# A change to a kernel

A Trainium2 kernel in raw Bass. Each change is traced through the code before it is run; then its result is given, and at the end why.

## The inputs

From the reference program:

~~~python
D_MODEL = 1024
BATCH = 1
SEQ = 1024
DEPTH = 1
DEC_BATCH = 1
DEC_SEQ = 64
PAST_LEN = 256
CHUNK = 64
Q_BLOCK = 128
N_HEADS = 8
HEAD_DIM = 64
ATTN_WIDTH = N_HEADS * HEAD_DIM
N_IDX_HEADS = 8
IDX_DIM = 64
TOPK_MAX = 256
GMLP_GROUPS = 4
GMLP_GROUP_DIM = 128
GMLP_WIDTH = GMLP_GROUPS * GMLP_GROUP_DIM
GMLP_CHUNK = 128
MIX_WIDTH = ATTN_WIDTH + GMLP_WIDTH
IN_SIZES = (ATTN_WIDTH, ATTN_WIDTH, ATTN_WIDTH, N_IDX_HEADS * IDX_DIM, IDX_DIM, N_IDX_HEADS, GMLP_WIDTH, GMLP_WIDTH)
IN_WIDTH = sum(IN_SIZES)
N_MEM = 256
MEM_HEADS = 4
MEM_HEAD_DIM = 128
MEM_WIDTH = MEM_HEADS * MEM_HEAD_DIM
D_FF = 4 * D_MODEL
EPS = 1e-6
LN_EPS = 1e-5
kernel_name = "hybrid_dsa_gmlp_stream_step"
_drawn_inputs = setup_inputs
def setup_inputs(seed: int = 0) -> dict:
    key = jax.random.key(seed)
    ks = jax.random.split(key, 32)
    f32 = jnp.float32
    nrm = lambda k, shape, scale: (jax.random.normal(k, shape, f32) * scale)
    gain = lambda k, shape: 1.0 + 0.01 * jax.random.normal(k, shape, f32)
    return {
        "x_prompt": nrm(ks[0], (BATCH, SEQ, D_MODEL), 1.0),
        "x_sample": nrm(ks[1], (DEC_BATCH, DEC_SEQ, D_MODEL), 1.0),
        "cache_attn_k": nrm(ks[2], (DEPTH, DEC_BATCH, PAST_LEN, N_HEADS, HEAD_DIM), 1.0),
        "cache_attn_v": nrm(ks[3], (DEPTH, DEC_BATCH, PAST_LEN, N_HEADS, HEAD_DIM), 1.0),
        "cache_idx_k": nrm(ks[4], (DEPTH, DEC_BATCH, PAST_LEN, IDX_DIM), 1.0),
        "cache_mem_k": nrm(ks[5], (DEPTH, DEC_BATCH, N_MEM, MEM_HEADS, MEM_HEAD_DIM), 1.0),
        "cache_mem_v": nrm(ks[6], (DEPTH, DEC_BATCH, N_MEM, MEM_HEADS, MEM_HEAD_DIM), 1.0),
        "mem_prompt": nrm(ks[7], (BATCH, N_MEM, D_MODEL), 1.0),
        "g_mix_pre": gain(ks[8], (DEPTH, D_MODEL)),
        "w_in": nrm(ks[9], (DEPTH, D_MODEL, IN_WIDTH), D_MODEL ** -0.5),
        "ln_gmlp_g": gain(ks[10], (DEPTH, GMLP_WIDTH)),
        "ln_gmlp_b": nrm(ks[11], (DEPTH, GMLP_WIDTH), 0.02),
        "w_s": nrm(ks[12], (DEPTH, GMLP_GROUPS, GMLP_CHUNK, GMLP_CHUNK), GMLP_CHUNK ** -0.5),
        "b_s": nrm(ks[13], (DEPTH, GMLP_GROUPS, GMLP_CHUNK), 0.1),
        "w_o": nrm(ks[14], (DEPTH, MIX_WIDTH, D_MODEL), MIX_WIDTH ** -0.5),
        "g_mix_post": gain(ks[15], (DEPTH, D_MODEL)),
        "g_mem_kv": gain(ks[16], (DEPTH, D_MODEL)),
        "w_mk": nrm(ks[17], (DEPTH, D_MODEL, MEM_WIDTH), D_MODEL ** -0.5),
        "w_mv": nrm(ks[18], (DEPTH, D_MODEL, MEM_WIDTH), D_MODEL ** -0.5),
        "g_mem_pre": gain(ks[19], (DEPTH, D_MODEL)),
        "w_mq": nrm(ks[20], (DEPTH, D_MODEL, MEM_WIDTH), D_MODEL ** -0.5),
        "w_mo": nrm(ks[21], (DEPTH, MEM_WIDTH, D_MODEL), MEM_WIDTH ** -0.5),
        "g_mem_post": gain(ks[22], (DEPTH, D_MODEL)),
        "g_ffn_pre": gain(ks[23], (DEPTH, D_MODEL)),
        "w1": nrm(ks[24], (DEPTH, D_MODEL, D_FF), D_MODEL ** -0.5),
        "w2": nrm(ks[25], (DEPTH, D_FF, D_MODEL), D_FF ** -0.5),
        "g_ffn_post": gain(ks[26], (DEPTH, D_MODEL)),
    }
def setup_inputs(seed=0):
    import zlib
    import numpy as np
    out = dict(_drawn_inputs(seed))
    spreads = {}
    factors = {'ln_gmlp_g': 5.442,
     'ln_gmlp_b': 2.755,
     'g_mix_post': 7.839,
     'g_mem_kv': 5.705,
     'g_mem_pre': 8.0,
     'g_mem_post': 8.0,
     'g_ffn_pre': 8.0,
     'g_ffn_post': 8.0}
    for name, (base, spread) in spreads.items():
        noise = np.random.default_rng([zlib.crc32(name.encode()), seed]).standard_normal(out[name].shape)
        drawn = base * np.exp(spread * noise) if base else spread * noise
        out[name] = jnp.asarray(drawn.astype(out[name].dtype))
    for name, factor in factors.items():
        out[name] = (out[name] * factor).astype(out[name].dtype)
    return out
~~~

## The kernel

This version passes the check below. Parts that the changes do not touch are left out, as marked.

~~~python
import concourse.bass as bass
from concourse import mybir
from contextlib import ExitStack
F32 = mybir.dt.float32
F32R = mybir.dt.float32r
BF16 = mybir.dt.bfloat16
I32 = mybir.dt.int32
ALU = mybir.AluOpType
ACT = mybir.ActivationFunctionType
AX = mybir.AxisListType
P = 128
D = 1024
KD = D // P
SEQ, DEC, PAST = 1024, 64, 256
T = SEQ + DEC
NP = SEQ // P
NT = NP + 1
# ... lines 18 to 22 left out
DFF = 4 * D
CHUNK = 64
# ... lines 25 to 34 left out
LIM = [P * (i + 1) for i in range(NP)] + [SKEYS]
MOFF = [sum(LIM[:i]) for i in range(NT)]
# ... lines 37 to 40 left out
W = 1024
AHEAD = 4
def rows_of(t):
    return DEC if t == NP else P
def tok(t):
    return slice(t * P, t * P + rows_of(t))
class Memory:
    def __init__(self, nc, at):
        self.nc, self.at = nc, at
    def put(self, name, shape, dtype=F32):
        size = mybir.dt.size(dtype)
        for n in shape[1:]:
            size *= n
        t = self.nc.alloc_sbuf_tensor_at(name, shape, dtype, offset=self.at)
        self.at = (self.at + size + 31) // 32 * 32
        return t
class Core:
    pass
class WeightStream:
    def __init__(self, c):
        self.loaded = [c.sem(f"w_loaded{i}") for i in range(2)]
        self.hi_done, self.lo_done, self.used = c.sem("w_hi_done"), c.sem("w_lo_done"), c.sem("w_used")
        self.first = 0
    def place(self, m, tag, slots=4):
# ... lines 65 to 70 stand in the diff
            sync.wait_ge(self.hi_done, g + off - 1)
            sync.wait_ge(self.lo_done, g + off - 1)
        dst = self.raw[:, g % 2, :]
        if len(src.shape) == 3:
            k, w = src.shape[1], src.shape[2]
            dst = self.raw[:, g % 2, 0:k * w].rearrange("p (k n) -> p k n", k=k)
        sync.dma_start(dst, src).then_inc(self.loaded[g % 2], 16)
    def split_hi(self, act, n, slot, used=None, off=0, width=W):
        g = self.first + n
        act.wait_ge(self.loaded[g % 2], off * 8 + 16 * (g // 2 + 1))
        if used is not None:
            act.wait_ge(self.used, self.first + used + off)
        act.activation(self.hi[:, slot, 0:width], self.raw[:, g % 2, 0:width], ACT.Copy).then_inc(self.hi_done, 1)
    def split_lo(self, pool, n, slot, off=0, width=W):
        g = self.first + n
        pool.wait_ge(self.hi_done, g + 1 + off)
        pool.tensor_tensor(self.lo[:, slot, 0:width], self.raw[:, g % 2, 0:width],
                           self.hi[:, slot, 0:width].bitcast(F32), ALU.subtract).then_inc(self.lo_done, 1)
    def split_both(self, pool, n, slot):
        g = self.first + n
        pool.wait_ge(self.loaded[g % 2], 16 * (g // 2 + 1))
        pool.tensor_copy(self.hi[:, slot, :], self.raw[:, g % 2, :]).then_inc(self.hi_done, 1)
        self.split_lo(pool, n, slot)
    def wait(self, pe, n, off=0):
        pe.wait_ge(self.hi_done, self.first + n + 1 + off)
        pe.wait_ge(self.lo_done, self.first + n + 1 + off)
    def wait_used(self, eng, n, off=0):
# ... lines 98 to 108 stand in the diff
    for k in range(len(xh)):
        for n, (x, w) in enumerate(((xh, wh), (xl, wh), (xh, wl))):
            last = pe.matmul(out, x[k], w[k], start=(k == 0 and n == 0), stop=(k == len(xh) - 1 and n == 2))
    return last
def by_features(w, o=0, n=4):
    return [w.rearrange("(k p) n -> p k n", p=P)[:, :, o + j * P:o + (j + 1) * P] for j in range(n)]
def by_rows(w, o=0):
    return [w.rearrange("(k p) n -> p k n", p=P)[:, 2 * q:2 * q + 2, o:o + 512] for q in range(4)]
def three_banks(ps, rows, bank, dst):
    yield ps[rows, bank:bank + 2, 0:384], dst[:, 0:768].rearrange("p (b n) -> p b n", b=2)
    yield ps[rows, bank + 2, 0:320], dst[:, 768:1088]
def halves(cols):
    return [cols] if cols <= 512 else [cols // 2] * 2
def norm_inputs(c, m):
    nc, ps = c.nc, c.ps
    XBUFS = 4
    xin = m.put("n_xin", [P, XBUFS, D])
    xn = m.put("n_xn", [P, 2, D])
    sq = m.put("n_sq", [P, D])
    g = m.put("n_g", [P, 2, D])
# ... lines 129 to 136 left out
    tr_done, hi_done, lo_done = sem("n_tr_done"), sem("n_hi_done"), sem("n_lo_done")
    ahead_at = [2, 4, 6, 8]
    assert len(ahead_at) == AHEAD
    def src(t):
        if t < NP:
            return c.x_prompt[0, tok(t), :]
# ... lines 143 to 145 left out
    def dst(hi, t):
        if t < NT:
            return (c.hth if hi else c.htl)[:, :, tok(t)]
        return (c.mth if hi else c.mtl)[:, :, (t - NT) * P:(t - NT + 1) * P]
    def pt(t):
        return ps[:, 2 * (t % 2):2 * (t % 2) + 2, :].rearrange("p b (k q) -> p (b k) q", q=P)
    with nc.Block() as block:
        @block.sync
        def _(sync):
            for t in range(N):
# ... lines 156 to 159 left out
                if t in ahead_at:
                    n = ahead_at.index(t)
                    c.w.load(sync, n, by_features(c.w_in[0], C_IQ)[n])
# ... lines 163 to 166 left out
        def _(pool):
# ... lines 168 to 172 left out
            for t in range(N):
                r = rows(t)
                pool.wait_ge(sq_done, t + 1)
                pool.tensor_scalar(ms[0:r, t:t + 1], ss[0:r, t:t + 1], 1.0 / D, EPS, ALU.mult, ALU.add).then_inc(ms_done, 1)
                pool.wait_ge(ms_done, t + 1)
                pool.tensor_tensor(rs[0:r, t:t + 1], ms[0:r, t:t + 1], c.neg_half[0:r, 0:1], ALU.pow).then_inc(rs_done, 1)
                if t - 2 in ahead_at:
                    c.w.split_lo(pool, ahead_at.index(t - 2), ahead_at.index(t - 2))
        @block.scalar
        def _(act):
# ... lines 183 to 190 left out
            for t in range(N):
# ... lines 192 to 194 left out
                act.activation(dst(True, t), pt(t)[:, :, 0:rows(t)], ACT.Copy).then_inc(hi_done, 1)
                if t in ahead_at:
                    c.w.split_hi(act, ahead_at.index(t), ahead_at.index(t))
        @block.vector
        def _(dve):
# ... lines 200 to 210 left out
            for t in range(N):
                if t + 1 < N:
                    scale(t + 1)
                dve.wait_ge(hi_done, t + 1)
                dve.tensor_tensor(dst(False, t), pt(t)[:, :, 0:rows(t)], dst(True, t).bitcast(F32),
                                  ALU.subtract).then_inc(lo_done, 1)
        @block.tensor
        def _(pe):
            pe.wait_ge(c.const_done, 3)
            for t in range(N):
                r = rows(t)
                pe.wait_ge(xn_done, t + 1)
                if t >= 2:
                    pe.wait_ge(lo_done, t - 1)
# ... lines 225 to 227 left out
def index_scores(c, m):
    nc, ps, sem = c.nc, c.ps, c.sem
# ... lines 230 to 241 left out
    tiles = by_features(c.w_in[0], C_IQ) + [c.w_in[0].rearrange("(k p) n -> p k n", p=P)[:, :, C_IK:C_IK + IKW]] + by_rows(c.w_mk[0]) + by_rows(c.w_mv[0])
    widths = [W] * 4 + [KD * IKW] + [W] * 8
# ... lines 244 to 246 left out
    with nc.Block() as block:
        @block.sync
        def _(sync):
            sync.dma_start(cik[:], c.cache_idx_k[0, 0].rearrange("(b p) e -> p b e", p=P)).then_inc(cache_in, 16)
            for n in range(AHEAD, NW):
                c.w.load(sync, n, tiles[n])
# ... lines 253 to 259 left out
            for n, tile in enumerate(by_features(c.w_in[0], C_Q)):
                c.w.load(sync, NW + n, tile)
# ... lines 262 to 265 left out
        def _(pool):
            for n in range(AHEAD, NW):
                c.w.split_lo(pool, n, n % 4, width=widths[n])
            c.w.wait_used(pool, NW)
            for n in range(AHEAD):
                c.w.split_both(pool, NW + n, n)
        @block.scalar
        def _(act):
            def split(n):
                c.w.split_hi(act, n, n % 4, n - 3 if n >= 4 else None, width=widths[n])
# ... lines 276 to 308 left out
            for u, (i, h) in enumerate(units):
# ... lines 310 to 320 left out
        def _(dve):
            for j in range(4):
                for hh in range(2):
                    r, o = slice(64 * hh, 64 * hh + 64), slice(64 - 64 * hh, 128 - 64 * hh)
                    hi = list(three_banks(ps, r, 3 * (j % 2), iq[r, 2 * j + hh, :]))
                    lo = list(three_banks(ps, r, 3 * (j % 2), iq[o, 2 * j + hh, :]))
                    for q in range(2):
                        dve.wait_ge(iq_hi, 4 * j + 2 * hh + q + 1)
                        dve.tensor_tensor(lo[q][1], hi[q][0], hi[q][1].bitcast(F32), ALU.subtract).then_inc(iq_lo, 1)
# ... lines 330 to 337 left out
            for u, (i, h) in enumerate(units):
# ... lines 339 to 350 left out
        def _(pe):
            for j in range(4):
# ... lines 353 to 355 left out
                gemm_features(c, pe, j, 3 * (j % 2)).then_inc(c.w.used, 1)
# ... lines 357 to 362 left out
            gemm_features(c, pe, 0, 0, IKW).then_inc(c.w.used, 1)
            def mkv_product(u):
# ... lines 365 to 370 left out
                slot = [(5 + 4 * out + k // 2) % 4 for k in range(KD)]
                cols = [slice(512 * (k % 2), 512 * (k % 2) + 512) for k in range(KD)]
                ms_ = slice(mt * P, (mt + 1) * P)
                last = gemm_tokens(pe, ps[:, 6 + u % 2, :], [c.mth[:, k, ms_] for k in range(KD)], [c.mtl[:, k, ms_] for k in range(KD)],
                            [c.w.hi[:, slot[k], cols[k]] for k in range(KD)], [c.w.lo[:, slot[k], cols[k]] for k in range(KD)])
                last.then_inc(mkv_mm if mt == 0 else c.w.used, 1 if mt == 0 else 4)
# ... lines 377 to 388 left out
            for u, (i, h) in enumerate(units):
# ... lines 390 to 393 left out
                for b, n in enumerate(halves(LIM[i])):
                    for q, keys in enumerate((ikh, ikl)):
                        last = pe.matmul(ps[0:r, 2 * (u % 3) + b, 0:n], iq[:, h, tok(i)], keys[:, k0 + b * n:k0 + b * n + n],
# ... lines 397 to 402 left out
def project_select(c, m, scratch):
    nc, ps, sem = c.nc, c.ps, c.sem
# ... lines 405 to 410 left out
    early = Memory(nc, scratch.at)
# ... lines 412 to 417 left out
    assert early.at <= scratch.at
# ... lines 419 to 428 left out
    tiles = [t for o in (C_Q, C_K, C_ZU) for t in by_features(c.w_in[0], o)] + [t for o in (C_V, C_ZV) for t in by_rows(c.w_in[0], o)]
# ... lines 430 to 435 left out
    def store_to(kind, t):
# ... lines 437 to 439 left out
        return (o[0][0, 0, tok(t)] if t < NP else o[1][0, 0]).rearrange("t h d -> t (h d)")
    with nc.Block() as block:
        @block.sync
        def _(sync):
            sync.dma_start(wsn, c.w_s[0].rearrange("g i j -> i g j")).then_inc(ws_in, 16)
            sync.dma_start(stage[:, 0:2, :], c.cache_attn_k[0, 0].rearrange("(b p) h d -> p b (h d)", p=P)).then_inc(cache_in, 16)
# ... lines 446 to 452 stand in the diff
                    store_range = range(0, NT)
                elif n == NW - 1:
                    store_range = range(NT, len(nat))
                else:
# ... lines 457 to 470 left out
        def _(pool):
            for n in range(AHEAD, NW):
                if n == AHEAD:
# ... lines 474 to 476 left out
                c.w.split_lo(pool, n, n % 4)
# ... lines 478 to 498 left out
        def _(act):
# ... lines 500 to 511 left out
            for j, i in enumerate(SEL):
# ... lines 513 to 519 left out
            for n in range(12):
                feature_tile(n)
                c.w.split_hi(act, n + 4, n % 4, n + 1)
            act.wait_ge(wtr_done, 1)
            act.activation(wst[:].rearrange("p g i -> p (g i)"), ps[:, WS_BANK, :], ACT.Copy).then_inc(wst_done, 1)
            for e, (kind, t) in enumerate(nat):
                if kind == "k":
                    for n in {0: (16, ), 1: (17, ), 2: (18, ), 3: (19, )}.get(t, ()):
                        c.w.split_hi(act, n, n % 4, 16)
# ... lines 529 to 546 left out
        def _(pe):
            evac = [0]
            for n in range(12):
# ... lines 550 to 559 left out
                gemm_features(c, pe, n % 4, 3 * (n % 2)).then_inc(c.w.used, 1)
# ... lines 561 to 574 left out
            for e, (kind, t) in enumerate(nat):
# ... lines 576 to 586 left out
                first = 12 if kind == "v" else 16
                if t == 0:
                    for q in range(4):
                        c.w.wait(pe, first + q)
                last = gemm_tokens(pe, ps[0:r, 6 + e % 2, :], [c.hth[:, k, tok(t)] for k in range(KD)], [c.htl[:, k, tok(t)] for k in range(KD)],
                                   [c.w.hi[:, k // 2, 512 * (k % 2):512 * (k % 2) + 512] for k in range(KD)],
                                   [c.w.lo[:, k // 2, 512 * (k % 2):512 * (k % 2) + 512] for k in range(KD)])
                if (kind, t) == ("v", NP):
                    last.then_inc(c.w.used, 4)
# ... lines 596 to 603 left out
            pe.sem_inc(c.w.used, 4)
        @block.vector
        def _(dve):
# ... lines 607 to 611 left out
            for i in reversed(range(NP)):
                late = c.mask[0:CHUNK, MOFF[i] + LIM[i] - CHUNK:MOFF[i] + LIM[i]]
                if i in SEL:
                    dve.memset(late, LEAST).then_inc(init_done, 1)
                else:
# ... lines 617 to 619 left out
                    dve.memset(late, MASKED).then_inc(init_done, 1)
# ... lines 621 to 652 left out
            for first, end in ((1, HIGH), (HIGH, 32)):
                with dve.Fori(first, end) as i:
# ... lines 655 to 658 left out
                if end == HIGH:
                    dve.sem_inc(high_used, 1)
# ... lines 661 to 680 left out
            for t in range(NT):
# ... lines 682 to 686 left out
                u = c.cat[:, NG:2 * NG, tok(t)]
                dve.tensor_tensor(u, s, u, ALU.mult).then_inc(gated, 1)
    c.w.end(NW)
class Loop:
    def __init__(self, sem, per, base=32):
        self.sem, self.per, self.base = sem, per, base
    def wait(self, eng, p, n):
        eng.wait_ge(self.sem, p * self.per + (self.base + n))
class Stacks:
    def __init__(self, c, m, gate):
        self.c, self.gate = c, gate
        self.kh = m.put("h_kh", [P, 2, KEYS], F32R)
        self.kl = m.put("h_kl", [P, 2, KEYS], F32R)
        self.qs = m.put("h_qs", [P, 2, T], F32R)
        self.hi, self.lo = (Loop(c.sem("h_stack_" + n), 6) for n in ("hi", "lo"))
# ... lines 702 to 706 left out
    def make_hi(self, p, hh, n, copy):
        k, q, r, o = self.parts(p, hh)
        if n < 2:
            copy(self.kh[64 * n:64 * n + 64, hh, :], k).then_inc(self.hi.sem, 1)
        else:
            copy(self.qs[r, hh, :], q).then_inc(self.hi.sem, 1)
    def make_lo(self, pool, p, hh, n):
        k, q, r, o = self.parts(p, hh)
        if n < 2:
            pool.tensor_tensor(self.kl[64 * n:64 * n + 64, hh, :], k, self.kh[r, hh, :].bitcast(F32), ALU.subtract).then_inc(self.lo.sem, 1)
        else:
            pool.tensor_tensor(self.qs[o, hh, :], q, self.qs[r, hh, :].bitcast(F32), ALU.subtract).then_inc(self.lo.sem, 1)
    def make_his(self, pool, p, hh):
        for n in range(3):
            self.hi.wait(pool, p, 3 * hh + n)
            pool.sem_inc(self.gate, 1)
            self.make_hi(p, hh, n, pool.tensor_copy)
    def make_los(self, pool, p, hh):
        for n in range(3):
            self.hi.wait(pool, p, 3 * hh + 3)
            self.lo.wait(pool, p, 3 * hh + n)
            pool.sem_inc(self.gate, 1)
            self.make_lo(pool, p, hh, n)
def attend_heads(c, m):
    nc, ps, sem = c.nc, c.ps, c.sem
    pts_out, gate = (sem("h_" + n) for n in ("pts_out", "gate"))
    stacks = Stacks(c, m, gate)
    kh, kl, qs, stack_hi, stack_lo = stacks.kh, stacks.kl, stacks.qs, stacks.hi, stacks.lo
# ... lines 735 to 755 left out
    with nc.Block() as block:
        @block.sync
        def _(sync):
            for s in loops:
                sync.sem_inc(s.sem, s.base)
            with sync.Fori(0, NG) as p:
# ... lines 762 to 767 left out
                sync.dma_start(c.w.raw[:, 1, :], c.w_o[0, bass.ds(p * P, P), :]).then_inc(wo_in.sem, 16)
        @block.scalar
        def _(act):
            def leave(p, u):
                hh, i = u // NT, u % NT
                pv_done.wait(act, p, OUTS * (hh - 1) + i // 2 + 1)
                for n, blocks in enumerate(groups[i]):
# ... lines 775 to 778 left out
                    if i < NP:
                        act.activation(pt[:, blocks[0]:blocks[0] + k, tok(i)], ps[:, b, 0:k * P].rearrange("p (k q) -> p k q", k=k), ACT.Copy).then_inc(tr_out.sem, 1)
# ... lines 781 to 792 left out
            with act.Fori(0, NG) as p:
                for u in range(U + 4):
                    if 1 <= u <= 3:
                        if u == 1:
                            qk_done.wait(act, p, 0)
                            act.sem_inc(gate, 1)
# ... lines 799 to 801 left out
                    for hh in range(2):
                        for x, tile in enumerate((3, 7, 8)):
# ... lines 804 to 813 left out
        def _(pool):
            def split(p):
                tile = bass.ds(p, 1)
                raw = c.w.raw[:, 1:2, :]
                wo_in.wait(pool, p, 16)
                stack_lo.wait(pool, p, 6)
                pool.sem_inc(gate, 1)
                pool.tensor_copy(c.w.hi[:, tile, :], raw).then_inc(wo_hi.sem, 1)
                wo_hi.wait(pool, p, 1)
                pool.sem_inc(gate, 1)
                pool.tensor_tensor(c.w.lo[:, tile, :], raw, c.w.hi[:, tile, :].bitcast(F32), ALU.subtract).then_inc(wo_lo.sem, 1)
# ... lines 825 to 834 left out
        def _(dve):
# ... lines 836 to 838 left out
            with dve.Fori(0, NG) as p:
                for u in range(U + 1):
                    if u < U:
# ... lines 842 to 847 left out
                        dve.sem_inc(gate, 1)
# ... lines 849 to 863 left out
        def _(pe):
            def transposes(p, u):
# ... lines 866 to 868 left out
                for n, blocks in enumerate(groups[i]):
                    q = turn(u) + n
                    tr_out.wait(pe, p, q - 1)
                    if i == NP:
                        pe.sem_inc(gate, 1)
                    for x, j in enumerate(blocks):
# ... lines 875 to 894 left out
            with pe.Fori(0, NG) as p:
                for u in range(U + 3):
                    if u < U:
# ... lines 898 to 906 left out
                        for b, n in enumerate(halves(LIM[i])):
                            for q, keys in enumerate((kh, kl)):
                                last = pe.matmul(ps[0:r, 2 * (u % 2) + b, 0:n], qs[:, hh, tok(i)], keys[:, hh, k0 + b * n:k0 + b * n + n],
                                                 start=(q == 0), stop=(q == 1))
                        last.then_inc(qk_done.sem, 1)
                    if u >= 3 and ((u - 3) % NT % 2 == 1 or (u - 3) % NT == NP):
                        output(p, u - 3)
# ... lines 914 to 923 stand in the diff
        self.ss, self.ms, self.rs = (m.put(tag + n, [P, 2 * NT + 2]) for n in ("_ss", "_ms", "_rs"))
        if g_pre is not None:
            self.xn = m.put(tag + "_xn", [P, D])
        self.x_in = [sem(tag + f"_x_in{i}") for i in range(2)]
        self.stored = [sem(tag + f"_stored{i}") for i in range(2)]
        self.g_in, self.sq_done, self.ms_done, self.rs_done = (sem(tag + n) for n in ("_g_in", "_sq_done", "_ms_done", "_rs_done"))
        self.normed, self.added, self.xn_done, self.tr_done, self.hi_done, self.lo_done = (
            sem(tag + n) for n in ("_normed", "_added", "_xn_done", "_tr_done", "_hi_done", "_lo_done"))
    def order(self, t, of_x):
        if self.g_pre is None:
# ... lines 934 to 937 left out
    def load_gains(self, sync):
        sync.dma_start(self.g[:, 0, :], self.g_post.partition_broadcast(P)).then_inc(self.g_in, 16)
        if self.g_pre is not None:
            sync.dma_start(self.g[:, 1, :], self.g_pre.partition_broadcast(P)).then_inc(self.g_in, 16)
    def load(self, sync, t):
        if t >= 2:
            sync.wait_ge(self.added, t - 1)
        sync.dma_start(self.x[0:rows_of(t), t % 2, :], self.x_src(t)).then_inc(self.x_in[t % 2], 16)
    def store(self, sync, t):
        sync.wait_ge(self.added, t + 1)
        sync.dma_start(self.x_dst(t), self.new[0:rows_of(t), t % 2, :]).then_inc(self.stored[t % 2], 16)
# ... lines 949 to 951 left out
    def square(self, act, t, of_x):
# ... lines 953 to 955 left out
        if of_x:
            act.wait_ge(self.added, t + 1)
        act.activation(self.junk[0:r, :].rearrange("p (b n) -> p b n", b=2), self.new[0:r, t % 2, :].rearrange("p (b n) -> p b n", b=2) if of_x else self.y(t),
                       ACT.Square, accum_out=self.ss[0:r, n:n + 1]).then_inc(self.sq_done, 1)
    def rstd(self, pool, t, of_x):
        r, n = rows_of(t), self.order(t, of_x)
        pool.wait_ge(self.sq_done, n + 1)
        pool.tensor_scalar(self.ms[0:r, n:n + 1], self.ss[0:r, n:n + 1], 1.0 / D, EPS, ALU.mult, ALU.add).then_inc(self.ms_done, 1)
        pool.wait_ge(self.ms_done, n + 1)
        pool.tensor_tensor(self.rs[0:r, n:n + 1], self.ms[0:r, n:n + 1], self.c.neg_half[0:r, 0:1], ALU.pow).then_inc(self.rs_done, 1)
    def add(self, dve, t):
        r, n = rows_of(t), self.order(t, False)
        if t == 0:
            dve.wait_ge(self.g_in, 16 if self.g_pre is None else 32)
        dve.wait_ge(self.rs_done, n + 1)
        if t >= 2:
            dve.wait_ge(self.stored[t % 2], 16 * (t // 2))
            if self.g_pre is not None:
                dve.wait_ge(self.xn_done, t - 1)
# ... lines 975 to 981 stand in the diff
        eng.wait_ge(self.normed, t + 1)
        eng.wait_ge(self.x_in[t % 2], 16 * (t // 2 + 1))
        eng.tensor_tensor(self.new[0:r, t % 2, :], self.new[0:r, t % 2, :], self.x[0:r, t % 2, :], ALU.add).then_inc(self.added, 1)
    def norm(self, dve, t):
# ... lines 986 to 991 left out
    def psum(self, t):
        b = self.trans_bank(t)
        return self.c.ps[:, b:b + 2, :].rearrange("p b (k q) -> p (b k) q", q=P)
    def transposes(self, pe, t):
        r = rows_of(t)
        pe.wait_ge(self.xn_done, t + 1)
        if t >= 1:
            pe.wait_ge(self.lo_done, t)
# ... lines 1000 to 1002 left out
    def hi(self, act, t):
        act.wait_ge(self.tr_done, t + 1)
        act.activation(self.c.hth[:, :, tok(t)], self.psum(t)[:, :, 0:rows_of(t)], ACT.Copy).then_inc(self.hi_done, 1)
    def lo(self, dve, t):
        dve.wait_ge(self.hi_done, t + 1)
        dve.tensor_tensor(self.c.htl[:, :, tok(t)], self.psum(t)[:, :, 0:rows_of(t)], self.c.hth[:, :, tok(t)].bitcast(F32),
                          ALU.subtract).then_inc(self.lo_done, 1)
    def act_step(self, act, t):
        if t < NT:
            self.square(act, t, False)
        if self.g_pre is not None:
            if 1 <= t <= NT:
                self.square(act, t - 1, True)
            if t >= 2:
                self.hi(act, t - 2)
# ... lines 1018 to 1024 stand in the diff
    def dve_step(self, dve, t):
        if t < NT:
            self.add(dve, t)
        if self.g_pre is not None:
            if 1 <= t <= NT:
# ... lines 1030 to 1036 stand in the diff
    c.w.hi = m.put("o_wh", [P, REST, W], F32R)
    c.w.lo = m.put("o_wl", [P, REST, W], F32R)
    wh = [ring_hi[:, k, :] for k in range(NG)] + [c.w.hi[:, k, :] for k in range(REST)]
    wl = [ring_lo[:, k, :] for k in range(NG)] + [c.w.lo[:, k, :] for k in range(REST)]
    e = Epilogue(c, m, "oe", lambda t: ps[0:rows_of(t), 2 * (t % 2):2 * (t % 2) + 2, :],
                 lambda t: c.x_prompt[0, tok(t), :] if t < NP else c.x_sample[0], lambda t: c.x1[tok(t), :],
                 c.g_mix_post, c.g_mem_pre, lambda t: 4 + 2 * (t % 2))
    cat_hi, cat_lo, y_done = (sem("o_" + n) for n in ("cat_hi", "cat_lo", "y_done"))
    wo = c.w_o[0].rearrange("(k p) n -> k p n", p=P)
    with nc.Block() as block:
        @block.sync
        def _(sync):
            for n in range(2):
                c.w.load(sync, n, wo[NG + n])
            e.load_gains(sync)
            e.load(sync, 0)
# ... lines 1053 to 1060 stand in the diff
                    e.load(sync, t + 2)
            e.all_stored(sync)
        @block.gpsimd
        def _(pool):
            for n in range(REST):
# ... lines 1066 to 1081 stand in the diff
                dve.wait_ge(cat_hi, t + 1)
                dve.tensor_tensor(c.htl[:, :, tok(t)], c.cat[:, :, tok(t)], c.hth[:, :, tok(t)].bitcast(F32), ALU.subtract).then_inc(cat_lo, 1)
            for t in range(NT + 2):
                e.dve_step(dve, t)
        @block.tensor
        def _(pe):
            for t in range(NT + 2):
                if t < NT:
                    r = rows_of(t)
                    pe.wait_ge(cat_lo, t + 1)
                    if t >= 2:
                        pe.wait_ge(e.normed, t - 1)
                    for k in range(KD):
                        if t == 0 and k >= NG:
                            c.w.wait(pe, k - NG)
                        for half in range(2):
                            n = slice(512 * half, 512 * half + 512)
                            for i, (x, w) in enumerate(((c.hth, wh), (c.htl, wh), (c.hth, wl))):
                                last = pe.matmul(ps[0:r, 2 * (t % 2) + half, :], x[:, k, tok(t)], w[k][:, n], start=(k == 0 and i == 0), stop=(k == KD - 1 and i == 2))
                    last.then_inc(y_done, 1)
# ... lines 1102 to 1110 stand in the diff
    km = m.put("m_k", [P, 2, MH, NMEM])
    vm = m.put("m_v", [P, 2, MB_, 512])
    pr = m.put("m_p", [P, 3, 2, NMEM])
# ... lines 1114 to 1120 stand in the diff
    scale = MHD ** -0.5
    wo = c.w_mo[0].rearrange("(k p) n -> k p n", p=P)
    tiles = by_features(c.w_mq[0]) + [wo[k] for k in range(4)]
    units = [(t, hp) for t in range(NT) for hp in range(2)]
    with nc.Block() as block:
        @block.sync
        def _(sync):
# ... lines 1128 to 1136 stand in the diff
            e.load(sync, 1)
            for t in range(NT):
                e.store(sync, t)
                if t + 2 < NT:
                    e.load(sync, t + 2)
# ... lines 1142 to 1164 stand in the diff
                    r = rows_of(t)
                    act.wait_ge(nm_done, u + 1)
                    if u >= 3:
                        act.wait_ge(tr_done, u - 2)
# ... lines 1169 to 1178 left out
                if u >= 3:
# ... lines 1180 to 1183 left out
                    act.activation(c.hth[:, 2 * hp:2 * hp + 2, tok(t)], ps[:, 4 + v % 2, 0:2 * P].rearrange("p (x q) -> p x q", q=P)[:, :, 0:r],
# ... lines 1185 to 1190 left out
        def _(dve):
            for u in range(len(units) + 3):
# ... lines 1193 to 1209 left out
                if u >= 3:
# ... lines 1211 to 1214 left out
                    dve.tensor_tensor(c.htl[:, 2 * hp:2 * hp + 2, tok(t)], ps[:, 4 + v % 2, 0:2 * P].rearrange("p (x q) -> p x q", q=P)[:, :, 0:r],
                                      c.hth[:, 2 * hp:2 * hp + 2, tok(t)].bitcast(F32), ALU.subtract).then_inc(o_lo, 1)
# ... lines 1217 to 1219 left out
        def _(pe):
            for j in range(4):
                if j in (1, 2):
                    s = j - 1
                    pe.wait_ge(kv_in, 64)
                    if s:
                        pe.wait_ge(k_done, s)
                    for h in range(MH):
# ... lines 1228 to 1237 stand in the diff
                if u < len(units):
                    t, hp = units[u]
                    r, s = rows_of(t), int(t == NP)
                    if u >= 2:
                        pe.wait_ge(exp_done, 2 * (u - 1))
                    for x in range(2):
                        last = pe.matmul(ps[0:r, u % 2, x * NMEM:(x + 1) * NMEM], qm[:, 2 * hp + x, tok(t)], km[:, s, 2 * hp + x, :], start=True, stop=True)
# ... lines 1245 to 1256 left out
                if u >= 3:
# ... lines 1258 to 1263 left out
                    for x in range(2):
                        h = 2 * hp + x
                        for b in range(MB_):
                            last = pe.matmul(ps[:, 4 + v % 2, x * P:x * P + r], vm[:, s, b, h * P:(h + 1) * P], pt[:, v % 2, 2 * x + b, 0:r],
# ... lines 1268 to 1274 stand in the diff
                    r = rows_of(t)
                    if t >= 2:
                        pe.wait_ge(e.normed, t - 1)
# ... lines 1278 to 1288 stand in the diff
    STEPS = DFF // (2 * P)
    LOOPS = (STEPS - 2) // 2
    fh = m.put("f_fh", [P, 2, 2, T], F32R)
    fl = m.put("f_fl", [P, 2, 2, T], F32R)
    y = m.put("f_y", [P, NT, D])
    late = Memory(nc, m.at)
    relu = m.put("f_relu", [P, T])
    sq = m.put("f_sq", [P, T])
    sq_end = m.at
    e = Epilogue(c, m, "fe", lambda t: y[0:rows_of(t), t, :].rearrange("p (b n) -> p b n", b=2),
                 lambda t: c.x2[tok(t), :], lambda t: c.o_y[0, tok(t), :] if t < NP else c.o_ys[0], c.g_ffn_post, None, None, late)
    assert late.at <= sq_end
# ... lines 1301 to 1306 left out
    def w1_tile(s, j, it=0):
        return w1[:, :, bass.ds(it * (4 * P) + (2 * s + j) * P, P)]
    def w2_tile(s, j, it=0):
        return w2[bass.ds(it * (4 * P) + (2 * s + j) * P, P), :]
    def a_tile(s, j):
        return j if s == 0 else 4 * s - 2 + j
    def b_tile(s, j):
        return 4 * s + 4 + j if s < STEPS - 1 else 4 * s + 2 + j
    def b_slot(s, j):
        return j if s == STEPS - 1 else 2 + j
    def every_step(eng, step):
# ... lines 1318 to 1320 left out
        step(STEPS - 1, 0)
    with nc.Block() as block:
        @block.sync
        def _(sync):
            sync.sem_inc(b_done, BASE)
# ... lines 1326 to 1332 stand in the diff
            e.load_gains(sync)
            e.load(sync, 0)
            e.load(sync, 1)
            load(0, 0)
            every_step(sync, load)
            for t in range(NT):
                e.store(sync, t)
                if t + 2 < NT:
                    e.load(sync, t + 2)
            e.all_stored(sync)
        @block.gpsimd
        def _(pool):
            def split(s, it):
                for j in range(2):
                    if s < STEPS - 1:
# ... lines 1348 to 1355 stand in the diff
            for t in range(NT + 1):
                e.pool_step(pool, t)
        @block.scalar
        def _(act):
            def step(s, it):
                for j in range(2):
# ... lines 1362 to 1366 left out
                    if s < STEPS - 1:
                        c.w.split_hi(act, a_tile(s + 1, j), j, off=it * 8)
                    act.wait_ge(sq_done, it * 4 + (2 * s + j + 1))
                    act.wait_ge(b_done, it * (2 * U) + (BASE + U * (s - 1)))
                    act.activation(fh[:, s % 2, j, :], sq[:, :], ACT.Copy).then_inc(f_hi, 1)
                if s < STEPS - 1:
# ... lines 1373 to 1380 stand in the diff
                act.wait_ge(y_added, BASE + U * (STEPS - 1) + 2 * t + 2)
                e.act_step(act, t)
        @block.vector
        def _(dve):
# ... lines 1385 to 1413 left out
            for t in range(NT + 1):
                if t < NT:
                    add(STEPS - 1, 2 * t, 0)
                    add(STEPS - 1, 2 * t + 1, 0)
                if t >= 1:
                    dve.wait_ge(y_added, BASE + U * (STEPS - 1) + 2 * t)
                    e.dve_step(dve, t - 1)
        @block.tensor
        def _(pe):
            def up(s, it):
                for j in range(2):
                    c.w.wait(pe, a_tile(s, j), off=it * 8)
                    if s:
                        pe.wait_ge(relu_done, it * 8 + (4 * s + 2 * j - 2))
                    gemm_features(c, pe, j, 3 * j).then_inc(a_done, 1)
            def down(s, it):
# ... lines 1430 to 1432 left out
                for u in range(U):
# ... lines 1434 to 1436 left out
                    last = gemm_tokens(pe, ps[0:rows_of(t), 6 + u % 2, :], [fh[:, s % 2, j, tok(t)] for j in range(2)], [fl[:, s % 2, j, tok(t)] for j in range(2)],
                                       [c.w.hi[:, b_slot(s, j), n] for j in range(2)], [c.w.lo[:, b_slot(s, j), n] for j in range(2)])
# ... lines 1439 to 1444 left out
            down(STEPS - 1, 0)
_INS = ["x_prompt", "x_sample", "cache_attn_k", "cache_attn_v", "cache_idx_k", "cache_mem_k", "cache_mem_v", "mem_prompt",
        "g_mix_pre", "w_in", "ln_gmlp_g", "ln_gmlp_b", "w_s", "b_s", "w_o", "g_mix_post", "g_mem_kv", "w_mk", "w_mv",
        "g_mem_pre", "w_mq", "w_mo", "g_mem_post", "g_ffn_pre", "w1", "w2", "g_ffn_post"]
_OUTS = [("o_y", (1, SEQ, D)), ("o_ys", (1, DEC, D)),
# ... lines 1450 to 1453 left out
def hybrid_stream_step(nc, ins, outs, phases=99, debug=None):
    with ExitStack() as stack:
# ... lines 1456 to 1458 left out
        (c.x_prompt, c.x_sample, c.cache_attn_k, c.cache_attn_v, c.cache_idx_k, c.cache_mem_k, c.cache_mem_v, c.mem_prompt,
         c.g_mix_pre, c.w_in, c.ln_gmlp_g, c.ln_gmlp_b, c.w_s, c.b_s, c.w_o, c.g_mix_post, c.g_mem_kv, c.w_mk, c.w_mv,
         c.g_mem_pre, c.w_mq, c.w_mo, c.g_mem_post, c.g_ffn_pre, c.w1, c.w2, c.g_ffn_post) = [
            ins[n][0] if n.startswith(("g_", "ln_")) else ins[n] for n in _INS]
        c.o_y, c.o_ys, c.o_kp, c.o_vp, c.o_ikp, c.o_mkp, c.o_mvp, c.o_ks, c.o_vs, c.o_iks, c.o_gv = [outs[n] for n, _ in _OUTS]
        c.ps = stack.enter_context(nc.psum_tensor("ps", [P, 8, 512], F32))
        c.x1 = nc.dram_tensor("x1", [T, D], F32, kind="Internal").ap()
        c.x2 = nc.dram_tensor("x2", [T, D], F32, kind="Internal").ap()
        m = Memory(nc, (nc.sbuf_base + 31) // 32 * 32)
# ... lines 1468 to 1470 left out
        cat_at = m.at
        c.cat = m.put("cat", [P, KD, T])
        mask_at = m.at
        c.mask = m.put("mask", [P, MCOLS])
        qk_at = m.at
        c.qt = m.put("qt", [P, NG, T])
        c.kt = m.put("kt", [P, NG, KEYS])
        small_at = m.at
        m.at = h_at = small_at + 8192
        c.hth = m.put("hth", [P, KD, T], F32R)
        c.htl = m.put("htl", [P, KD, T], F32R)
        ring_at = m.at
        c.w = WeightStream(c)
        c.w.place(m, "ring")
        assert m.at <= nc.sbuf_usable_end, m.at
        mem = Memory(nc, qk_at)
        c.mth = mem.put("mth", [P, KD, NMEM], F32R)
        c.mtl = mem.put("mtl", [P, KD, NMEM], F32R)
        norm_inputs(c, Memory(nc, cat_at))
        if phases >= 2:
            iq_mem = Memory(nc, cat_at)
            c.iq_at = iq_mem
            index_scores(c, mem)
            assert mem.at <= h_at
        if phases >= 3:
            project_select(c, Memory(nc, small_at), Memory(nc, cat_at))
        if phases >= 5:
            h = Memory(nc, small_at)
            attend_heads(c, h)
# ... lines 1500 to 1510 stand in the diff
            feed_forward(c, f)
            assert f.at <= h_at, (f.at, h_at)
        if debug:
            debug(nc, c)
# ... lines 1515 to 1529 left out
~~~

## The check

Each version is built for the chip and then run in the instruction-level simulator with its race detector on. The run must end, and the outputs must be finite and agree with the reference within bounds. A version can fail by a data race, a semaphore race, a deadlock, NaN or inf, wrong values, a read of memory that it has not written, or a refusal by the build. The simulator fills memory that was never written with NaN and refuses most reads of bytes that still belong to an earlier tile.

## Change 1, to the kernel above

~~~diff
--- before.py
+++ after.py
@@ -65,6 +65,11 @@
         self.raw = m.put(f"w_raw_{tag}", [P, 2, W])
         self.hi = m.put(f"w_hi_{tag}", [P, slots, W], F32R)
         self.lo = m.put(f"w_lo_{tag}", [P, slots, W], F32R)
+    def in_slots(self, hi, lo):
+        w = WeightStream.__new__(WeightStream)
+        w.loaded, w.hi_done, w.lo_done, w.used, w.first, w.raw = self.loaded, self.hi_done, self.lo_done, self.used, self.first, self.raw
+        w.hi, w.lo = hi, lo
+        return w
     def load(self, sync, n, src, off=0):
         g = self.first + n
         if g >= 2:
@@ -98,11 +103,12 @@
         eng.wait_ge(self.used, self.first + n + off)
     def end(self, n):
         self.first += n
-def gemm_features(c, pe, slot, bank, width=P):
+def gemm_features(c, pe, slot, bank, width=P, w=None):
+    w = w or c.w
     for k in range(KD):
-        for n, (w, x) in enumerate(((c.w.hi, c.hth), (c.w.hi, c.htl), (c.w.lo, c.hth))):
+        for n, (part, x) in enumerate(((w.hi, c.hth), (w.hi, c.htl), (w.lo, c.hth))):
             for b, (o, size) in enumerate(TB):
-                last = pe.matmul(c.ps[0:width, bank + b, 0:size], w[:, slot, k * width:(k + 1) * width],
+                last = pe.matmul(c.ps[0:width, bank + b, 0:size], part[:, slot, k * width:(k + 1) * width],
                                  x[:, k, o:o + size], start=(k == 0 and n == 0), stop=(k == KD - 1 and n == 2))
     return last
 def gemm_tokens(pe, out, xh, xl, wh, wl):
@@ -446,7 +452,7 @@
             sync.dma_start(bsb[:].rearrange("p g i -> p (g i)"), c.b_s[0].rearrange("g i -> (g i)").partition_broadcast(P)).then_inc(ln_in, 16)
             for n in range(AHEAD, NW):
                 c.w.load(sync, n, tiles[n])
-                if n == 15:
+                if n == 17:
                     sync.wait_ge(high_used, 1)
                     sync.dma_start(lng[:, 0, :], c.ln_gmlp_g.partition_broadcast(P)).then_inc(ln_in, 16)
                     sync.dma_start(lng[:, 1, :], c.ln_gmlp_b.partition_broadcast(P)).then_inc(ln_in, 16)
@@ -914,10 +920,10 @@
                     if 2 <= u < U + 2:
                         transposes(p, u - 2)
 class Epilogue:
-    def __init__(self, c, m, tag, y, x_src, x_dst, g_post, g_pre, trans_bank, late=None):
+    def __init__(self, c, m, tag, y, x_src, x_dst, g_post, g_pre, trans_bank, late=None, x_room=None):
         sem = c.sem
         self.c, self.y, self.x_src, self.x_dst, self.g_post, self.g_pre, self.trans_bank = c, y, x_src, x_dst, g_post, g_pre, trans_bank
-        self.x = m.put(tag + "_x", [P, 2, D])
+        self.x = (x_room or m).put(tag + "_x", [P, 2, D])
         self.new = (late or m).put(tag + "_new", [P, 2, D])
         self.g = m.put(tag + "_g", [P, 1 if g_pre is None else 2, D])
         self.junk = m.put(tag + "_junk", [P, D], BF16)
@@ -975,7 +981,7 @@
         new = self.new[0:r, t % 2, :].rearrange("p (b n) -> p b n", b=2)
         dve.scalar_tensor_tensor(out=new, in0=self.y(t), scalar=self.rs[0:r, n:n + 1], in1=self.g[0:r, 0, :].rearrange("p (b n) -> p b n", b=2),
                                  op0=ALU.mult, op1=ALU.mult).then_inc(self.normed, 1)
-        if self.g_pre is not None:
+        if self.g_pre is not None or t >= NT - 2:
             self.residual(dve, t)
     def residual(self, eng, t):
         r = rows_of(t)
@@ -1018,7 +1024,7 @@
     def pool_step(self, pool, t):
         if t < NT:
             self.rstd(pool, t, False)
-        if self.g_pre is None and t >= 1:
+        if self.g_pre is None and 1 <= t < NT - 1:
             self.residual(pool, t - 1)
         if self.g_pre is not None and 1 <= t <= NT:
             self.rstd(pool, t - 1, True)
@@ -1030,7 +1036,7 @@
                 self.norm(dve, t - 1)
             if t >= 2:
                 self.lo(dve, t - 2)
-def mix_output(c, m):
+def mix_output(c, m, ahead):
     nc, ps, sem = c.nc, c.ps, c.sem
     ring_hi, ring_lo = c.w.hi, c.w.lo
     REST = KD - NG
@@ -1053,8 +1059,8 @@
             e.load(sync, 1)
             for n in range(2, REST):
                 c.w.load(sync, n, wo[NG + n])
-            for n in range(2):
-                c.w.load(sync, REST + n, by_features(c.w_mq[0])[n])
+            for n, tile in enumerate(by_features(c.w_mq[0])):
+                c.w.load(sync, REST + n, tile)
             for t in range(NT):
                 e.store(sync, t)
                 if t + 2 < NT:
@@ -1066,16 +1072,21 @@
                 c.w.split_lo(pool, n, n)
             for t in range(NT + 1):
                 e.pool_step(pool, t)
+                if t < AHEAD:
+                    ahead.split_lo(pool, REST + t, t)
         @block.scalar
         def _(act):
             for t in range(NT):
                 act.activation(c.hth[:, :, tok(t)], c.cat[:, :, tok(t)], ACT.Copy).then_inc(cat_hi, 1)
                 if 1 <= t <= REST:
                     c.w.split_hi(act, t - 1, t - 1)
+            act.wait_ge(cat_lo, NT)
             for t in range(NT + 2):
                 if t < NT:
                     act.wait_ge(y_done, t + 1)
                 e.act_step(act, t)
+                if t < AHEAD:
+                    ahead.split_hi(act, REST + t, t)
         @block.vector
         def _(dve):
             for t in range(NT):
@@ -1102,9 +1113,9 @@
                 if t >= 2:
                     e.transposes(pe, t - 2)
             pe.sem_inc(c.w.used, REST)
+    c.w.hi, c.w.lo = ring_hi, ring_lo
     c.w.end(REST)
-    c.w.hi, c.w.lo = ring_hi, ring_lo
-def memory_attend(c, m):
+def memory_attend(c, m, w, rooms):
     nc, ps, sem = c.nc, c.ps, c.sem
     qm = m.put("m_q", [P, MH, T])
     kn = m.put("m_kn", [P, 2, MB_, 512])
@@ -1114,7 +1125,7 @@
     pt = m.put("m_pt", [P, 2, 4, P])
     mx, nm, su, rc = (m.put("m_" + n, [P, 2, 2]) for n in ("mx", "nm", "su", "rc"))
     e = Epilogue(c, m, "me", lambda t: ps[0:rows_of(t), 2 * (t % 2):2 * (t % 2) + 2, :],
-                 lambda t: c.x1[tok(t), :], lambda t: c.x2[tok(t), :], c.g_mem_post, c.g_ffn_pre, lambda t: 4 + 2 * (t % 2))
+                 lambda t: c.x1[tok(t), :], lambda t: c.x2[tok(t), :], c.g_mem_post, c.g_ffn_pre, lambda t: 4 + 2 * (t % 2), *rooms)
     kv_in, ktr_done, k_done, q_done = (sem("m_" + n) for n in ("kv_in", "ktr_done", "k_done", "q_done"))
     lg_done, mx_done, nm_done, exp_done, rc_done, scaled, tr_done, pt_done, pv_done, o_hi, o_lo, y_done = (
         sem("m_" + n) for n in ("lg_done", "mx_done", "nm_done", "exp_done", "rc_done", "scaled", "tr_done", "pt_done", "pv_done", "o_hi", "o_lo", "y_done"))
@@ -1128,9 +1139,9 @@
             for s, (k, v) in enumerate(((c.o_mkp, c.o_mvp), (c.cache_mem_k, c.cache_mem_v))):
                 sync.dma_start(kn[:, s], k[0, 0].rearrange("(b p) h d -> p b (h d)", p=P)).then_inc(kv_in, 16)
                 sync.dma_start(vm[:, s], v[0, 0].rearrange("(b p) h d -> p b (h d)", p=P)).then_inc(kv_in, 16)
-            for n in range(2, 8):
+            for n in range(AHEAD, 8):
                 c.w.load(sync, n, tiles[n])
-            for n in range(2):
+            for n in range(AHEAD):
                 c.w.load(sync, 8 + n, by_features(c.w1[0])[n])
             e.load_gains(sync)
             e.load(sync, 0)
@@ -1142,23 +1153,23 @@
             e.all_stored(sync)
         @block.gpsimd
         def _(pool):
-            for n in range(8):
-                c.w.split_lo(pool, n, n % 4)
+            for n in range(AHEAD, 8):
+                w.split_lo(pool, n, n % 4)
+            for n in range(2):
+                c.w.split_both(pool, 8 + n, n)
             for t in range(NT + 1):
                 e.pool_step(pool, t)
         @block.scalar
         def _(act):
-            for n in range(4):
-                c.w.split_hi(act, n, n)
             for j in range(4):
                 if j in (1, 2):
                     s = j - 1
                     act.wait_ge(ktr_done, s + 1)
                     act.activation(km[:, s].rearrange("p (x h) m -> p x (h m)", x=2), ps[:, 6:8, :], ACT.Copy).then_inc(k_done, 1)
-                c.w.wait_used(act, j + 1)
+                w.wait_used(act, j + 1)
                 for src, dst in three_banks(ps, slice(0, P), 3 * (j % 2), qm[:, j, :]):
                     act.activation(dst, src, ACT.Copy).then_inc(q_done, 1)
-                c.w.split_hi(act, 4 + j, j, j + 1)
+                w.split_hi(act, 4 + j, j, j + 1)
             for u in range(len(units) + 3):
                 if u < len(units):
                     t, hp = units[u]
@@ -1228,10 +1239,10 @@
                         for b in range(MB_):
                             last = pe.transpose(ps[:, 6 + h // 2, (h % 2) * NMEM + b * P:(h % 2) * NMEM + (b + 1) * P], kn[:, s, b, h * P:(h + 1) * P], c.ident[:])
                     last.then_inc(ktr_done, 1)
-                c.w.wait(pe, j)
+                w.wait(pe, j)
                 if j >= 2:
                     pe.wait_ge(q_done, 2 * (j - 1))
-                gemm_features(c, pe, j, 3 * (j % 2)).then_inc(c.w.used, 1)
+                gemm_features(c, pe, j, 3 * (j % 2), w=w).then_inc(w.used, 1)
             pe.wait_ge(q_done, 8)
             pe.wait_ge(k_done, 2)
             for u in range(len(units) + 3):
@@ -1268,7 +1279,7 @@
                                              start=(b == 0), stop=(b == MB_ - 1))
                     last.then_inc(pv_done, 1)
             for n in range(4, 8):
-                c.w.wait(pe, n)
+                w.wait(pe, n)
             pe.wait_ge(o_lo, len(units))
             for t in range(NT + 2):
                 if t < NT:
@@ -1278,11 +1289,11 @@
                     for half in range(2):
                         n = slice(512 * half, 512 * half + 512)
                         last = gemm_tokens(pe, ps[0:r, 2 * (t % 2) + half, :], [c.hth[:, k, tok(t)] for k in range(4)], [c.htl[:, k, tok(t)] for k in range(4)],
-                                           [c.w.hi[:, k, n] for k in range(4)], [c.w.lo[:, k, n] for k in range(4)])
+                                           [w.hi[:, k, n] for k in range(4)], [w.lo[:, k, n] for k in range(4)])
                     last.then_inc(y_done, 1)
                 if t >= 2:
                     e.transposes(pe, t - 2)
-            pe.sem_inc(c.w.used, 4)
+            pe.sem_inc(w.used, 4)
     c.w.end(8)
 def feed_forward(c, m):
     nc, ps, sem = c.nc, c.ps, c.sem
@@ -1326,7 +1337,7 @@
             sync.sem_inc(y_added, BASE)
             def load(s, it):
                 for j in range(2):
-                    if s < STEPS - 1:
+                    if 0 < s < STEPS - 1:
                         c.w.load(sync, a_tile(s + 1, j), w1_tile(s + 1, j, it), off=it * 8)
                 for j in range(2):
                     c.w.load(sync, b_tile(s, j), w2_tile(s, j, it), off=it * 8)
@@ -1348,8 +1359,6 @@
                         c.w.split_lo(pool, a_tile(s + 1, j), j, off=it * 8)
                 for j in range(2):
                     c.w.split_lo(pool, b_tile(s, j), b_slot(s, j), off=it * 8)
-            for j in range(2):
-                c.w.split_lo(pool, a_tile(0, j), j)
             pool.memset(y[:].rearrange("p t n -> p (t n)"), 0.0).then_inc(y_zero, 1)
             split(0, 0)
             every_step(pool, split)
@@ -1373,8 +1382,6 @@
                     act.wait_ge(b_done, it * (2 * U) + (BASE + U * s))
                 for j in range(2):
                     c.w.split_hi(act, b_tile(s, j), b_slot(s, j), off=it * 8)
-            for j in range(2):
-                c.w.split_hi(act, a_tile(0, j), j)
             step(0, 0)
             every_step(act, step)
             for t in range(NT):
@@ -1500,11 +1507,15 @@
             assert h.at <= ring_at + 4 * W
         if phases >= 6:
             o = Memory(nc, mask_at)
-            mix_output(c, o)
+            slots = Memory(nc, cat_at)
+            cat_hi = slots.put("cat_w_hi", [P, AHEAD, W], F32R)
+            cat_lo = slots.put("cat_w_lo", [P, AHEAD, W], F32R)
+            mix_output(c, o, c.w.in_slots(cat_hi, cat_lo))
             assert o.at <= h_at, (o.at, h_at)
         if phases >= 7:
-            a = Memory(nc, cat_at)
-            memory_attend(c, a)
+            a = Memory(nc, slots.at)
+            rooms = [Memory(nc, ring_at + 4 * W * (2 + 4 * part + 2)) for part in range(2)]
+            memory_attend(c, a, c.w.in_slots(cat_hi, cat_lo), rooms)
             assert a.at <= h_at, (a.at, h_at)
         if phases >= 8:
             f = Memory(nc, cat_at)
~~~

### Trace

1. Hunks in order.
- `in_slots`: a second WeightStream sharing semaphores, `first` (copied as an int) and `raw`, with its own hi and lo.
- `gemm_features`: optional `w`; loop name `part`.
- project_select: the gain loads move from n == 15 to n == 17.
- Epilogue: `x_room` for `x`; with no g_pre, residual for t >= NT - 2 goes to the vector engine, and pool does t - 1 for t in 1..7.
- mix_output: `ahead` stream; four w_mq tiles loaded instead of two; act and pool split them; `act.wait_ge(cat_lo, NT)`.
- memory_attend: uses `w`; loads n from 4; loads four w1 tiles at 8..11; pool does `split_both` on two of them; rooms for x and new.
- feed_forward: the loads, split_lo and split_hi for tiles 0 and 1 go, and the load of tiles 2 and 3 at s = 0 goes.
- Driver: `cat_w_hi`, `cat_w_lo` at cat_at, `slots`, `rooms`.

2. Does the copied `first` stay right? `in_slots` is called before mix_output, when first = F. The mix_output copy numbers tiles REST + t from F. With KD = 8 and NG = 4 (heads in pairs, `wh` has KD entries), REST = 4. Then `c.w.end(REST)` makes F + 4, and the second `in_slots` call is evaluated after that, so w.first = F + 4. Tile n of `w` is g = F + 4 + n, and ahead tile REST + t is F + 4 + t: the same four tiles. Consistent.

3. Load gating in mix_output. `load` for g >= 2 waits hi_done and lo_done >= g - 1, that is, until tile g - 2 is split. For REST + 0 it needs F + 2 done + 1, met by the act loop over 1 <= t <= 4 and pool's first loop. REST + 2 needs hi_done and lo_done >= F + 5, which is ahead tile 0. REST + 3 needs ahead tile 1.
The sync queue issues these loads before `e.store(sync, 0)` and before `e.load(sync, 2)`. Act reaches ahead.split_hi(0) after `e.act_step(act, 0)`, which needs y_done 1 only. At t = 1, act waits y_done 2 and `square(0, True)` waits added >= 1. The vector add for t = 0 needs rs_done from pool, x tile 0 loaded, normed. Pool t = 0: rstd(0), then ahead.split_lo(0), waiting hi_done F + 5. Act provides that after square 0. Fine.
Act t = 1: y_done 2, square(1, False), square(0, True) on added 1, then split_hi(1). Pool t = 1: rstd(1), rstd(0, True), split_lo(1). No store needed so far. REST + 2 issued after ahead 0, REST + 3 after ahead 1.
Act t = 2: y_done 3 wants pe, which at t = 2 waits normed 1; then e.transposes(0). square(2, False), square(1, True) on added 2, needing x tile 1, already loaded. hi(0) waits tr_done 1, from xn_done 1. split_hi(2) needs loaded for REST + 2, issued after tile 0's split. Vector add at t = 2 waits `stored[0]` >= 16 from store 0, which sync issues after REST + 3, gated on ahead 1, which happened at t = 1. No cycle there.

4. Waits in mix_output's split_hi: `used` is None for ahead, so nothing but loaded. What was in cat? The hi slots overlay cat at cat_at: AHEAD * W * 4 = 16384 bytes each, 32768 total; cat is 8 * 1088 * 4 = 34816 bytes. So both fit inside cat, which lies before mask_at, where `o` starts. Readers of cat in mix_output: act's `act.activation(c.hth..., c.cat...)`, on act itself, and the vector subtract for cat_lo. `act.wait_ge(cat_lo, NT)` follows both: cat_lo reaches 9 after all subtracts, which themselves waited cat_hi 9. Writes of `cat_hi` by act and `cat_lo` by pool (after hi_done of the tile) come later. No SBUF race.

5. Is the cat_lo wait a deadlock? The vector loop for t in 0..8 waits only cat_hi t + 1, supplied by act's first loop. That loop includes `c.w.split_hi` for 0..3, waiting on loads: n = 2, 3 need lo_done F + 1 and F + 2 from pool. Sync issues load_gains and e.load(0), e.load(1) with no waits. Fine.

6. Does raw get reused safely? Ahead tile 0 sits in raw slot parity (F + 4) % 2, overwritten by F + 6 only after both halves. Does mix_output's memory leave raw alone? It did before with two tiles carried over; the block end with four: REST + 2 and REST + 3 are split at t = 2, 3 by act (`t < AHEAD`, AHEAD = 4) and pool range(NT + 1). All done in the block.

7. hi_done as a count: act increments at g = F..F+3, then F+4..F+7 in order. Only act here, so the order is monotone. In memory_attend, act increments for n = 4..7 and pool's `split_both` for 8, 9 increments hi_done. Pool: `w.split_lo(pool, 7, 3)` first waits hi_done >= F + 12, so all act increments precede. Then split_both(8) waits loaded, copies, increments. Good order.

8. memory_attend loads. Sync: kv DMAs, then n = 4..7: tile 4 needs hi_done, lo_done >= F4 + 3 (F4 = F + 4), met from ahead. Tile 6 needs tile 4 split: act's `w.split_hi(act, 4 + j, j, j + 1)`. Then 8..11: `c.w.load(sync, 8 + n, ...)`. Tile 8 needs tile 6 split; tile 10 needs tile 8 split, done by pool's split_both after 7; tile 11 needs tile 9. Pool's split_both(9) waits for load 9, which needs tile 7 split. No wait on store. Pool waits nothing else before the epilogue. Tiles 10 and 11 remain in raw, unsplit, at block end.

9. Where does split_both write? `c.w.hi[:, 0]` and `[:, 1]`, the ring slots, as `c.w.hi = ring_hi` is restored before end. Last readers of ring slots: mix_output's pe through `wh` entries 0..3, in the previous block. Does the block end order pe against pool? Blocks are used throughout as phase separators, but further evidence: pool's split_lo(4) waits on hi_done of tile 4, after `w.wait_used(act, 1)`, itself by pe in this block, after all mix_output matmuls complete in order. Closed twice.

10. rooms: ring_at + 4 * W * (2 + 4 * part + 2). The ring starts with raw 2 * W floats, then hi 4, then lo 4. Part 0: offset 4 * W * 4, i.e. hi slots 2 and 3; part 1: 2 + 4 + 2 = 8, lo slots 2 and 3. Each holds [P, 2, D] = 8192 bytes, two slots exactly. `*rooms` fills the positional after trans_bank: `late` = hi room for `new`, `x_room` = lo room for `x`. Split_both only writes slots 0 and 1. In memory_attend nothing else touches ring slots 2, 3. Are the earlier readers done? x is loaded by sync's e.load(0) after tile 11's load, which follows the pool chain. Ordered.

11. feed_forward then: tiles 0, 1 split in slots 0 and 1; tiles 2, 3 raw. `c.w.end(8)`: first = F4 + 8. a_tile(0, j) = j, a_tile(1, j) = 2 + j, so w1 feature tiles 0..3 match `w1_tile(s, j)` with columns (2s + j) * P. At s = 0 the load skips a_tile(1) and begins with b_tile(0, j) = 4, 5, waiting hi/lo_done for tiles 2, 3. `split(0, 0)` in pool and step(0) in act still do `a_tile(s + 1, j)` = 2, 3 into slots j. split_hi there is called without `used`; what precedes it are lines left out (1362 to 1366). Pe up(0) reads slots 0, 1 and raises a_done; that part is unchanged. `c.w.wait(pe, 0)` is met by the earlier splits. `used` is not waited on in these prints.
every_step starts where? Its body is left out; LOOPS from STEPS - 2 suggests steps 1, 2 with `it`. With `0 < s` only step 0 changes.

12. Do feed_forward buffers overlap the ring's slots 2, 3 while stores of x2 are pending? `e.all_stored(sync)` runs before the block end. Slots 2, 3 in feed_forward hold b tiles. `new` in the ring is read by store DMAs and squares, finished before. And f starts at cat_at, with `f_fh` overlaying `w`'s cat slots; the pe readers end with memory_attend.

13. Semaphore `used`: memory_attend increments: 4 of 1, then 4 = 8, matching end(8). Mix: REST. Act's `w.wait_used(act, j + 1)` uses w.first. used before equals F + 4 after mix's `pe.sem_inc(c.w.used, REST)`. But that sem_inc sits after pending matmuls; a sequencer increment may fire early, yet act waits F4 + 1, which needs the gemm's own increment. Fine.

14. Change in add's residual for feed_forward: vector does t = 7, 8; pool for t - 1 in 0..6, since 1 <= t < 8. NT - 2 = 7. All nine covered. Order of `added`: the counter must rise in tile order. Pool does residual(6) at pool step 7, after `rstd(7)`. Vector add(7) needs rs_done 8, from pool's rstd(7), which precedes pool's residual(6) in pool_step. So vector can go on to normed(7) and residual(7): its waits are `normed` 8 and x_in[1], neither on pool's residual 6.

15. Can residual(7) finish before residual(6)? Vector's add(7) first waits `stored[1]` >= 16 * 3 = 48: stores 1, 3, 5. Store 5 waits added >= 6, so residuals 0..5 are done, but not 6. x tile 7's load waits added >= t - 1 = 6, likewise not 7. So pool's residual(6) and vector's residual(7) both raise `added` from 6 with nothing ordering them. The wait `sync.wait_ge(self.added, 7)` for store 6 can be met by either increment: if the vector's lands first, store 6 reads `new` slot 0 while pool still writes it.
Is there another ordering? Pool's step 7 runs rstd(7) (ms, then rs with a wait), then residual(6), whose waits are normed 7 and x_in[0]. Vector, after rs_done 8, runs scalar_tensor_tensor, then residual(7). Between rs_done 8 and the two increments there is no edge. The load of tile 8 also waits added >= 7 and overwrites x slot 0, which residual(6) reads. Could lines 975-981 wait? The shown add runs from `t == 0` to residual without gap. act's `square` for feed_forward is not of_x. Vector add(8) has stored[0] >= 64, store 6, which does follow added 7, though also the ambiguous one.

16. Space check: a = slots.at = cat_at + 32768, growth 32 KiB minus 16 KiB of x and new moved out. Total cannot be formed (NMEM, MB_ lines left out); the assert `a.at <= h_at` guards it. Previous room ran from cat_at through mask, qk and 8192.

17. project_select's n == 17: load 17 waits tile 15's splits, done in the 12 loop; high_used arrives from vector independently. Tiles 16 and 17 are split at ("k", 0) and ("k", 1) after `used` 16, and loads 18, 19 follow the gain DMAs in the sync queue. Pool's later use of lng is in lines left out; moving the loads behind tile 17's load needs 15's split only, at act n = 11. Does feature tile 11 need lng? If the gain reader is ("zv") at tiles 16 onward, no cycle is visible; unseen lines decide.

18. Weighing: steps 2 to 13 hold. Step 15 is a real unordered pair of increments on `fe_added` from two engines, with store 6 and load 8 waiting on a value either can meet. A race detector would report the semaphore first, since the wait at 7 is reached by different increments; the data race on `new` and `x` slot 0 follows from it. The forecast is a semaphore race in the feed-forward epilogue.

Verdict before the run: it fails with a semaphore race (chance of passing: 13 in 100).

### Result

The version failed with a semaphore race.

~~~text
SemaphoreRace: DVE (I-8537) increments semaphore 243:fe_added from 7 to 8 and is not ordered after SP (I-7830)'s wait for it >= 7, which can be met by Pool (I-7947) (incremented it to 7) and also by this update: on hardware the wait may pass after either.
~~~

## Trying a fix

Step 15 found this: `fe_added` is `added`; Pool (I-7947) raises it to 7 in `residual(6)`, DVE (I-8537) to 8 in `residual(7)`, and SP (I-7830) waits for 7. A repair can order DVE's increment after Pool's; a wait in `add` does so and keeps the move.

~~~diff
--- before.py
+++ after.py
@@ -982,4 +982,6 @@
         dve.scalar_tensor_tensor(out=new, in0=self.y(t), scalar=self.rs[0:r, n:n + 1], in1=self.g[0:r, 0, :].rearrange("p (b n) -> p b n", b=2),
                                  op0=ALU.mult, op1=ALU.mult).then_inc(self.normed, 1)
+        if self.g_pre is None and t >= NT - 2:
+            dve.wait_ge(self.added, t)
         if self.g_pre is not None or t >= NT - 2:
             self.residual(dve, t)
~~~

With t = 7 the vector engine waits for `added` >= 7, which only Pool's `residual(6)` completes, so its increment follows every one that SP's wait counts. With t = 8 it waits on its own count of 8. No cycle appears: `residual(6)` needs `rstd(7)`, `normed` 7 and x tile 6, all available earlier. No memory is added. The remaining risk is a fault hidden behind this one, perhaps in lines left out. Chance of passing: 87 in 100.

The patched version passed the check.

The pass confirms that the added wait closes the reported race and that it brings no deadlock; the patched version was not run on a chip. The patch cures the fault. At t = 8 the wait is for the vector engine's own increment and hands nothing over. Given up is any overlap of residual(7) with residual(6); the residuals of tiles 7 and 8 stay on the vector engine. The other hunks were not tested alone.

## Why change 1 failed

The rule comes from the message: a wait must not be one that either of two unordered increments can meet. Before the change one in-order engine, Pool, ran every `fe` residual, so no second engine could raise `added`.

A chip could be harmed: the Trainium skill's architecture page says engines run in parallel and synchronise only through semaphores, so `store(6)` could send a half-added `new` slot. That harm is not run.

The trace in hindsight. Step 15 decided it, with the right engines, values and waits. The data race on `new` and on `x` slot 0 that the step also names would follow from the same missing edge; no message showed it, and the patched version has the edge.

Step 1 is false in "the loads, split_lo and split_hi for tiles 0 and 1 go": the diff removes only the splits of tiles 0 and 1 there. The load it drops in feed_forward is that of tiles 2 and 3; tiles 0 and 1 were already loaded in memory_attend, as 8 and 9.

Steps 11, 16 and 17 rest partly on left-out lines. The patched version's pass settles their doubts for the build and the simulator only.

To carry over. When part of a loop's increments of one counting semaphore moves to a second engine, check at the hand-over iteration that the second engine's first increment is ordered after the first engine's last one, or else after every wait that this increment could meet too early. A wait on an earlier stage, here `rs_done`, does not give that order.
